# A change to a kernel

A Trainium2 kernel in raw Bass. Each change is traced through the code before it is run; then its result is given, and at the end why.

## The inputs

From the reference program:

~~~python
D_MODEL = 1024
BATCH = 1
SEQ = 512
DEPTH = 1
CHUNK = 64
Q_BLOCK = 128
FOX_HEADS = 8
FOX_HEAD_DIM = 64
FOX_WIDTH = FOX_HEADS * FOX_HEAD_DIM
GLA_HEADS = 4
GLA_KEY_DIM = 128
GLA_VAL_DIM = 256
GLA_QK_WIDTH = GLA_HEADS * GLA_KEY_DIM
GLA_V_WIDTH = GLA_HEADS * GLA_VAL_DIM
GLA_GATE_RANK = 16
GLA_GATE_TEMP = 16.0
GLA_NORM_EPS = 1e-5
PEER_HEADS = 8
PEER_N_KEYS = 128
PEER_N_EXPERTS = PEER_N_KEYS * PEER_N_KEYS
PEER_QUERY_DIM = 256
PEER_HALF = PEER_QUERY_DIM // 2
PEER_TOPK = 16
PEER_TOKEN_BLOCK = 128
ALPHA = (2.0 * DEPTH) ** 0.25
BETA = (8.0 * DEPTH) ** -0.25
LN_EPS = 1e-5
IN_SPLIT_SIZES = (FOX_WIDTH, FOX_WIDTH, FOX_WIDTH, FOX_HEADS,
                  GLA_QK_WIDTH, GLA_QK_WIDTH, GLA_V_WIDTH, GLA_V_WIDTH, GLA_GATE_RANK,
                  D_MODEL, D_MODEL)
IN_WIDTH = sum(IN_SPLIT_SIZES)
IN_SPLIT_POINTS = tuple(int(v) for v in np.cumsum(IN_SPLIT_SIZES)[:-1])
kernel_name = "hybrid_fox_gla_peer_block"
_drawn_inputs = setup_inputs
def setup_inputs(seed: int = 0) -> dict:
    key = jax.random.key(seed)
    ks = jax.random.split(key, 17)
    f32 = jnp.float32
    nrm = lambda k, shape: jax.random.normal(k, shape, f32)
    L = DEPTH
    return {
        "x": nrm(ks[0], (BATCH, SEQ, D_MODEL)),
        "w_in": nrm(ks[1], (L, D_MODEL, IN_WIDTH)) * D_MODEL ** -0.5,
        "fox_f_bias": 3.0 + 0.5 * nrm(ks[2], (L, FOX_HEADS)),
        "gla_gate_up": nrm(ks[3], (L, GLA_GATE_RANK, GLA_QK_WIDTH)) * GLA_GATE_RANK ** -0.5,
        "gla_gate_bias": 0.1 * nrm(ks[4], (L, GLA_QK_WIDTH)),
        "gla_norm_gain": 1.0 + 0.02 * nrm(ks[5], (L, GLA_HEADS, GLA_VAL_DIM)),
        "w_out_fox": nrm(ks[6], (L, FOX_WIDTH, D_MODEL)) * FOX_WIDTH ** -0.5,
        "w_out_gla": nrm(ks[7], (L, GLA_V_WIDTH, D_MODEL)) * GLA_V_WIDTH ** -0.5,
        "w_out": nrm(ks[8], (L, D_MODEL, D_MODEL)) * (D_MODEL ** -0.5 * BETA),
        "ln1_gain": 1.0 + 0.02 * nrm(ks[9], (L, D_MODEL)),
        "ln1_bias": 0.02 * nrm(ks[10], (L, D_MODEL)),
        "peer_w_query": nrm(ks[11], (L, D_MODEL, PEER_HEADS, PEER_QUERY_DIM)) * D_MODEL ** -0.5,
        "peer_sub_keys": nrm(ks[12], (L, PEER_HEADS, 2, PEER_N_KEYS, PEER_HALF)) * PEER_HALF ** -0.5,
        "peer_expert_u": nrm(ks[13], (L, PEER_N_EXPERTS, D_MODEL)) * D_MODEL ** -0.5,
        "peer_expert_v": nrm(ks[14], (L, PEER_N_EXPERTS, D_MODEL)) * BETA,
        "ln2_gain": 1.0 + 0.02 * nrm(ks[15], (L, D_MODEL)),
        "ln2_bias": 0.02 * nrm(ks[16], (L, D_MODEL)),
    }
def setup_inputs(seed=0):
    import zlib
    import numpy as np
    out = dict(_drawn_inputs(seed))
    spreads = {}
    factors = {'gla_norm_gain': 3.729, 'ln2_gain': 2.862, 'ln2_bias': 2.858}
    for name, (base, spread) in spreads.items():
        noise = np.random.default_rng([zlib.crc32(name.encode()), seed]).standard_normal(out[name].shape)
        drawn = base * np.exp(spread * noise) if base else spread * noise
        out[name] = __import__('jax').numpy.asarray(drawn.astype(out[name].dtype))
    for name, factor in factors.items():
        out[name] = (out[name] * factor).astype(out[name].dtype)
    return out
~~~

## The kernel

This version passes the check below. Parts that the changes do not touch are left out, as marked.

~~~python
from contextlib import ExitStack
import concourse.bass as bass
from concourse import mybir
ALU = mybir.AluOpType
ACT = mybir.ActivationFunctionType
AX = mybir.AxisListType
F32 = mybir.dt.float32
F32R = mybir.dt.float32r
BF16 = mybir.dt.bfloat16
U32 = mybir.dt.uint32
P = 128
D = 1024
S = 512
KC = D // P
TB = S // P
CHUNK = 64
NCH = S // CHUNK
FH, FD = 8, 64
GH, GK, GV = 4, 128, 256
GRANK = 16
SMALL = 32 + GRANK
GATE_TEMP = 16.0
PH = 8
NKEY = 128
TOPK = 16
HP = 2 * PH
ALPHA = 2.0 ** 0.25
EPS = 1e-5
NEG = -1e30
NEG_REPLACE = -3.0e38
QW = 1024
RING = 8
STAGE = 4
UNIT = 4
NUNIT = NKEY // UNIT
KIB = 1024
NPICK = PH * TOPK
ND = S - P
DENSE = TB - 1
HEAD_PICKS = TOPK
FILLS = 32
FIRST_FILL = 10
WT = 6
UNITS_HELD = 3
GATHER = 8
TILE_US = 5.44
Q_LATE = 4
Q_SOON = 3
POOL_TILES = 14
FIRST_BEST_US = 11.5
EXP_AT = {6: 0, 19: 1, 33: 2, 48: 3}
Q_SLOTS = 8
SC_SLOTS = 4
WIDE, NARROW = 4, 4
NCAND = WIDE * TOPK + (TOPK - WIDE) * NARROW
CHUNK_PICKS = 8
FIRST_PICK = 6
LAST_PICK = 122
LN_FIRST = 123
TAIL_TILES = 5
WARM = 3
FIRST_BESIDE, BESIDE, FIRST_SCATTER = 10, 2, 14
EARLY_CELLS, PAIR_CELLS, LATE_CELLS = 155, 216, 13
PAIR_FIRST, PAIRS = 56, 32
PAIR_END = PAIR_FIRST + 2 * PAIRS
COMBINE_AT = PAIR_FIRST - 4
HALF = S // 2
HK = KC // 2
def picks_by(v):
    return max(0, min(NPICK, (v - FIRST_PICK + 1) * NPICK // (LAST_PICK - FIRST_PICK + 1)))
def tile_due(cell):
    first = BESIDE * (POOL_TILES - FIRST_BESIDE)
    if cell < EARLY_CELLS:
        return FIRST_SCATTER + max(0, cell - first) * (PAIR_FIRST - FIRST_SCATTER) // (EARLY_CELLS - first)
    return PAIR_END + (cell - EARLY_CELLS - PAIR_CELLS) * 3 // LATE_CELLS
def product_due(cell):
    return (cell - EARLY_CELLS) * 7 * PAIRS // PAIR_CELLS + 1
def product_at(q, part):
    if part <= 1:
        return part if q == 0 else 7 * q - 1 + part
    order = 7 * q + (3, 2, 4, 5).index(part) + 2 if part < 6 else 7 * q + 8
    return order - 2 if part == 6 and q == PAIRS - 1 else order
def on_vector(tile):
    return tile >= POOL_TILES
def build(nc, xT, x, mix_stream, fox_stream, small_w, fox_f_bias, gate_up, gate_bias, gla_gain,
          ln1_gain, ln1_bias, ln2_gain, ln2_bias, keysT, expert_uT, expert_v, out):
    gate_dram = nc.dram_tensor("gate_scratch", [NKEY, P, ND], F32, kind="Internal").ap()
    act_dram = nc.dram_tensor("activation_scratch", [NKEY, P, S], F32, kind="Internal").ap()
    with ExitStack() as ctx:
        origin = (nc.sbuf_base + 127) // 128 * 128
        ctx.enter_context(nc.sbuf_tensor("arena", [P, (411 * KIB // 2 + 128) // 4], F32))
        def at(name, shape, dt, kib):
            return nc.alloc_sbuf_tensor_at(name, shape, dt, offset=origin + int(kib * KIB))
# ... lines 94 to 98 left out
        Q = 112
# ... lines 100 to 140 left out
        cand = at("cand", [P, PH, TOPK * TOPK], F32, Q + 68)
        scat_idx = at("scat_idx", [P, DENSE, NPICK], U32, Q + 76)
        scat_gate = at("scat_gate", [P, DENSE, NPICK], F32, Q + 77.5)
        gat = at("gat", [P, GATHER, D], F32, 80)
        mix_hi = [at(f"mix_hi{j}", [P, HK, HALF], F32R, Q + 20 + 8 * j) for j in range(4)]
# ... lines 146 to 148 left out
        kept = at("kept", [P, 4, HALF], F32, Q + 52)
        gates = [at(f"gates{i}", [P, UNIT, ND], F32, q) for i, q in enumerate((Q + 20, Q + 26, Q + 44))]
        act = [at(f"act{i}", [P, UNIT, ND], F32, q) for i, q in enumerate((Q + 32, Q + 38, Q + 52))]
        wt_hi = at("wt_hi", [P, WT, ND], F32R, Q + 60)
        wt_lo = at("wt_lo", [P, WT, ND], F32R, Q + 69)
        ln_g2 = at("ln_g2", [P, D], F32, 80)
        ln_b2 = at("ln_b2", [P, D], F32, 84)
        E = Q + 80
# ... lines 157 to 177 left out
        ijg = at("ijg", [P, 2, 3, P], F32, E + 7)
        raw_gate = at("raw_gate", [P, NPICK], F32, E + 3)
        cell_no = at("cell_no", [P, NPICK], F32, E + 3.5)
        aidx = at("aidx", [P, NPICK], U32, E + 10)
        zeros = at("zeros", [P, P], F32, E + 13)
        spare = at("spare", [P, P], F32, E + 10.5)
        eidx = at("eidx", [P, NPICK], U32, E + 0.5)
        weight = at("weight", [P, NPICK], F32, E + 1)
        act_out = [at("act_out_a", [P, S], F32, Q + 56), at("act_out_b", [P, S], F32, Q + 58)]
        stats = tiny[:, 0:48]
# ... lines 188 to 197 left out
        f_bias = tiny[0:FH, 224:225]
        g0 = tiny[:, 64:64 + NPICK]
        token = tiny[:, 226:227]
        gsum = tiny[:, 232:240]
        grec = tiny[:, 240:248]
        bank = [ctx.enter_context(nc.psum_tensor(f"bank{i}", [P, 512], F32)) for i in range(8)]
# ... lines 204 to 206 left out
        def sem(name):
            return ctx.enter_context(nc.semaphore(name))
        landed = [sem(f"landed{i}") for i in range(STAGE)]
        hi_done, split_done, quarter_used = sem("hi_done"), sem("split_done"), sem("quarter_used")
        const_made, pool_step = sem("const_made"), sem("pool_step")
        xt_in = [sem(f"xt_in{i}") for i in range(5)]
        small_in, gate_up_in, bias_in, gla_gain_in, gain_in = sem("small_in"), sem("gate_up_in"), sem("bias_in"), sem("gla_gain_in"), sem("gain_in")
        xt_hi, xt_split = sem("xt_hi"), sem("xt_split")
        sel_made, sel_ready = sem("sel_made"), sem("sel_ready")
        small_done, glr_ready, ff_ready, cum_ready = sem("small_done"), sem("glr_ready"), sem("ff_ready"), sem("cum_ready")
        aux_done, proj_evac = sem("aux_done"), sem("proj_evac")
        la_ready, kdec_ready = sem("la_ready"), sem("kdec_ready")
        warm_made = sem("warm_made")
        ind_made, tot_turned, etot_ready = sem("ind_made"), sem("tot_turned"), sem("etot_ready")
        z_parts, later_ready, la_hi_done, la_split = sem("z_parts"), sem("later_ready"), sem("la_hi_done"), sem("la_split")
        fill_done, fill_evac = sem("fill_done"), sem("fill_evac")
        fox_logits, fox_max, fox_exp, fox_norm = sem("fox_logits"), sem("fox_max"), sem("fox_exp"), sem("fox_norm")
        fox_turned, fox_pT, fox_pv, fox_hi, fox_split = sem("fox_turned"), sem("fox_pT"), sem("fox_pv"), sem("fox_hi"), sem("fox_split")
        kv_done, state_done, o_read, o_evac = sem("kv_done"), sem("state_done"), sem("o_read"), sem("o_evac")
        rms_sqrt, silu_ready, o_gated = sem("rms_sqrt"), sem("silu_ready"), sem("o_gated")
        wout_done = sem("wout_done")
        oT_done, oT_hi, oT_split = sem("oT_done"), sem("oT_hi"), sem("oT_split")
        sig_ready, merged, m_hi_done, m_split = sem("sig_ready"), sem("merged"), sem("m_hi_done"), sem("m_split")
        x_in, ln_var, ln_sqrt, x1_ready, acc_ready = sem("x_in"), sem("ln_var"), sem("ln_sqrt"), sem("x1_ready"), sem("acc_ready")
        x1T_done, x1T_hi, x1T_split = sem("x1T_done"), sem("x1T_hi"), sem("x1T_split")
        q_evac, keys_in = sem("q_evac"), sem("keys_in")
        q_part, q_tokens, q_turned = sem("q_part"), sem("q_tokens"), sem("q_turned")
        sc_done, sc_evac, first_done = sem("sc_done"), sem("sc_evac"), sem("first_done")
        best_ready, gate_exp, eidx_ready = sem("best_ready"), sem("gate_exp"), sem("eidx_ready")
        zeros_made, zero_filled, scat_ready = sem("zeros_made"), sem("zero_filled"), sem("scat_ready")
        scattered = [sem(f"scattered{b}") for b in range(DENSE)]
        gathered = [sem(f"gathered{i}") for i in range(GATHER)]
        act_got = [sem(f"act_got{i}") for i in range(NPICK // CHUNK_PICKS)]
        picked, value_split = sem("picked"), sem("value_split")
        act_written = [sem("act_written_a"), sem("act_written_b")]
        gates_in = [sem(f"gates_in{i}") for i in range(UNITS_HELD)]
        act_in = [sem(f"act_in{i}") for i in range(UNITS_HELD)]
        gelu_done, wt_mul, wt_hi_done, wt_done = sem("gelu_done"), sem("wt_mul"), sem("wt_hi_done"), sem("wt_done")
        ffn_done = sem("ffn_done")
        ln2_in, ln2_var, ln2_sqrt, y_ready, y_out = sem("ln2_in"), sem("ln2_var"), sem("ln2_sqrt"), sem("y_ready"), sem("y_out")
        act_step, dve_step = sem("act_step"), sem("dve_step")
        mix_made, mix_rounded, mix_split = sem("mix_made"), sem("mix_rounded"), sem("mix_split")
        sum_made, part_hi, part_done = sem("sum_made"), sem("part_hi"), sem("part_done")
        prod_done, kept_done, joined = sem("prod_done"), sem("kept_done"), sem("joined")
        n_proj = 9 * 4
        first_merge = n_proj
        first_wout = first_merge + 4 * KC
        first_query = first_wout + 8
        first_expert = first_query + HP
        first_value = first_expert + NKEY
        HEADS = [(0, h) for h in range(4)]
        for b in range(DENSE):
            for h in range(4):
                HEADS += [(b, h + 4)] + [(b + 1, h)] * (b + 1 < DENSE)
        CELLS = [(b, h, k) for b, h in HEADS for k in range(h * HEAD_PICKS, (h + 1) * HEAD_PICKS)]
        X_PIECES = [0, 1, 2, 4, 6, 8]
        PT_UNITS = ["fq", "fk", "z", "fv", "sfx", "tot"]
        AUX = ["z", "sfx", "tot"]
        FILL = [("gk", r) for r in range(TB)] + [("gq", r) for r in range(TB)]
        FILL += [(name, r) for name in ("gv0", "gv1", "gg0", "gg1") for r in range(TB)]
        FILL_LAG = 2
        STREAMED = ["fq", "fk", "fv", "gk", "gq", "gv0", "gv1", "gg0", "gg1"]
        first_fill = 4 * STREAMED.index("gk")
        def fill_quarters_used(halves):
            used = 0
            for h in range(halves):
                name, r = FILL[h // 2]
                if name == "gq":
                    used += h % 2
                elif r == TB - 1:
                    used += 2
            return used
        def wait_fill(eng, p):
            name, r = FILL[p]
            if name == "gq":
                eng.wait_ge(quarter_used, first_fill + 4 + r + 1)
            elif r == TB - 1:
                eng.wait_ge(quarter_used, 4 * STREAMED.index(name) + 4)
            else:
                eng.wait_ge(fill_done, sum(q != "gq" and rr < TB - 1 for q, rr in FILL[:p + 1]))
        def fox_at(i):
            c, j = divmod(i, 2 * TB)
            return 2 * c + j % 2, j // 2
        q_bank = [bank[c] for c in range(Q_LATE)] + [bank[4 + c % 2] for c in range(Q_LATE, HP)]
        score_bank = [bank[5 if c == 0 else (6, 1, 2, 3)[c % 4]] for c in range(HP)]
        def score_event(c):
            return c + 1 if c < Q_LATE else c + 2
        def wait_product(eng, name, r):
            if name in AUX:
                eng.wait_ge(aux_done, 4 * AUX.index(name) + r + 1)
            else:
                by_column = name in ("fq", "fk", "gq")
                eng.wait_ge(quarter_used, 4 * STREAMED.index(name) + (r + 1 if by_column else 4))
        def wait_split(eng, n):
            tile = n - first_expert
            if PAIR_FIRST <= tile < PAIR_END:
                eng.wait_ge(part_done, 7 * ((tile - PAIR_FIRST) // 2 + 1))
            elif on_vector(tile):
                eng.wait_ge(value_split, sum(on_vector(k) and not PAIR_FIRST <= k < PAIR_END for k in range(tile + 1)))
            else:
                eng.wait_ge(split_done, n + 1 - sum(on_vector(k) for k in range(tile + 1)))
        def part_slot(q, part):
            group = ((first_expert + PAIR_FIRST) // 4 + q) % 2
            slot = 4 * group + part // 2
            return slot, slice(part % 2 * 512, part % 2 * 512 + 512)
# ... lines 312 to 314 left out
            def load(n, src, width=QW):
                if n >= STAGE:
                    wait_split(sp, n - STAGE)
                sp.dma_start(stage[:, n % STAGE, 0:width], src).then_inc(landed[n % STAGE], 16)
            def load_x(j):
                k = slice(X_PIECES[j], X_PIECES[j + 1])
                sp.dma_start(xT_raw[:, k, :], xT[:, k, :]).then_inc(xt_in[j], 16)
            def zero_fill(f):
                if f == 0:
                    sp.wait_ge(zeros_made, 1)
                u = NKEY * ND // P // FILLS
                cells = gate_dram.rearrange("i j t -> (i j t)").rearrange("(p n c) -> p n c", p=P, c=P)
                sp.dma_start(cells[:, u * f:u * f + u, :],
                             zeros[:].unsqueeze(1).broadcast_to([P, u, P])).then_inc(zero_filled, 16)
# ... lines 329 to 356 left out
        def _(pool):
            steps = [0]
            def step(ins):
                steps[0] += 1
                ins.then_inc(pool_step, 1)
                pool.wait_ge(pool_step, steps[0])
            step(nc.gpsimd.memset(ident[:], 0.0))
            step(nc.gpsimd.memset(ident_b[:], 0.0))
# ... lines 365 to 385 left out
            def split_low(n, slot, width):
                pool.wait_ge(hi_done, n + 1)
                nc.gpsimd.tensor_tensor(w_lo[:, slot, 0:width], stage[:, slot % STAGE, 0:width],
                                        w_hi[:, slot, 0:width], ALU.subtract).then_inc(split_done, 1)
            def make_head_sel():
                step(nc.gpsimd.memset(head_sel_raw[:], 0.0))
                for q in range(4):
                    ins = nc.gpsimd.affine_select(out=head_sel_raw[:], in_=head_sel_raw[:], compare_op=ALU.not_equal,
                                                  fill=-1.0, base=-32 * q, pattern=[[-1, FH], [0, P]], channel_multiplier=1)
                    if q < 3:
                        step(ins)
                ins.then_inc(sel_made, 1)
            for n in range(1, first_expert):
                if n == 1:
                    pool.wait_ge(split_done, 1)
                    pool.wait_ge(xt_split, KC)
                if n == 6:
                    make_head_sel()
                if n == first_query:
                    pool.wait_ge(x1_ready, TB - 1)
                fox = first_merge <= n < first_wout and (n - first_merge) % 4 == 3
                split_low(n, n % RING, 512 if fox else QW)
            acts = act_dram.rearrange("i j (t o) -> (i j t) o", o=1)
            rows = expert_v.rearrange("e p c -> (e p) c")
            def gather_act(k):
                nc.gpsimd.indirect_dma_start(out=weight[:, k:k + 1], out_offset=None, in_=acts,
                                             in_offset=bass.IndirectOffsetOnAxis(ap=aidx[:, k:k + 1], axis=0)
                                             ).then_inc(act_got[k // CHUNK_PICKS], 16)
            def gather_row(k):
                if k >= GATHER:
                    pool.wait_ge(picked, 2 * (k - GATHER + 1))
                nc.gpsimd.indirect_dma_start(out=gat[:, k % GATHER, :], out_offset=None, in_=rows,
                                             in_offset=bass.IndirectOffsetOnAxis(ap=eidx[:, k:k + 1], axis=0)
                                             ).then_inc(gathered[k % GATHER], 16)
            gate_cells = gate_dram.rearrange("i j (t o) -> (i j t) o", o=1)
            def scatter(cell):
                b, h, k = CELLS[cell]
                if k % HEAD_PICKS == 0:
                    pool.wait_ge(scat_ready, PH * b + h + 1)
                    if h >= 1:
                        pool.wait_ge(scattered[b], 16 * HEAD_PICKS * h)
                nc.gpsimd.indirect_dma_start(out=gate_cells,
                                             out_offset=bass.IndirectOffsetOnAxis(ap=scat_idx[:, b, k:k + 1], axis=0),
                                             in_=scat_gate[:, b, k:k + 1], in_offset=None).then_inc(scattered[b], 16)
            sent = 0
            for tile in range(POOL_TILES):
                split_low(first_expert + tile, (first_expert + tile) % RING, QW)
                if tile == FIRST_BESIDE:
                    pool.wait_ge(zero_filled, 16 * FILLS)
                if tile >= FIRST_BESIDE:
                    for _ in range(BESIDE):
                        scatter(sent)
                        sent += 1
            for cell in range(sent, NPICK * DENSE):
                if EARLY_CELLS <= cell < EARLY_CELLS + PAIR_CELLS:
                    pool.wait_ge(prod_done, product_due(cell))
                elif tile_due(cell) > tile_due(cell - 1):
                    pool.wait_ge(quarter_used, first_expert + tile_due(cell))
                scatter(cell)
            pool.wait_ge(eidx_ready, 1)
            pool.wait_ge(quarter_used, first_value)
            for k in range(4):
                gather_row(k)
            for parity in range(2):
                pool.wait_ge(act_written[parity], 16 * NKEY // 2)
            for k in range(CHUNK_PICKS):
                gather_act(k)
            acts_due = CHUNK_PICKS
            for k in range(4, NPICK):
                gather_row(k)
                while acts_due < min(NPICK, 2 * k, k + 2 * CHUNK_PICKS):
                    gather_act(acts_due)
                    acts_due += 1
        @block.tensor
        def _(pe):
            mm, tr = nc.tensor.matmul, nc.tensor.transpose
            def mm3(dst, l_hi, l_lo, r_hi, r_lo, first, last, used_before=0):
                ins = mm(dst, l_lo, r_hi, start=first, stop=False)
                if used_before:
                    ins.then_inc(quarter_used, used_before)
                mm(dst, l_hi, r_lo, start=False, stop=False)
                return mm(dst, l_hi, r_hi, start=False, stop=last)
            quarter = [0]
            def columns(dst, a_hi, a_lo, kc=KC):
                n = quarter[0]
                pe.wait_ge(split_done, n + 1)
                s = n % RING
                for k in range(kc):
                    c = slice(k * P, (k + 1) * P)
                    ins = mm3(dst, w_hi[:, s, c], w_lo[:, s, c], a_hi[:, k, :], a_lo[:, k, :], k == 0, k == kc - 1)
                quarter[0] += 1
                return ins.then_inc(quarter_used, 1)
# ... lines 478 to 510 left out
            ins.then_inc(small_done, 1)
            for u, name in enumerate(PT_UNITS):
                b = bank[4 * (u % 2):4 * (u % 2) + 4]
                if u == 1:
# ... lines 515 to 540 left out
            NS = FH * TB
# ... lines 542 to 577 left out
            def logits(i):
                h, qb = fox_at(i)
                c, w = h // 2, (qb + 1) * P
                pair = [(fox_bank[a], slice(64 * a, 64 * a + 64), h + a) for a in range(2)]
                for L, r, head in pair:
                    mm(L[:, 0:w], fqT[r, c, qb * P:w], fkT[r, c, 0:w], start=True, stop=False)
                for L, r, head in pair:
                    mm(L[:, 0:w], head_sel[r, head, :], cum_parts[r, 0:w], start=False, stop=False)
                for L, r, head in pair:
                    mm(L[:, qb * P:w], ident_b[:], mask_b[:], start=False, stop=True).then_inc(fox_logits, 1)
            def turn_probs(s):
                h, qb = fox_at(s)
                pe.wait_ge(fox_norm, s + 1)
                if s >= 2:
                    pe.wait_ge(fox_pT, s - 1)
                for kb in range(qb + 1):
                    ins = tr(bank[3 + s % 2][:, kb * P:(kb + 1) * P], probs[:, s % 4, kb * P:(kb + 1) * P], ident[:])
                ins.then_inc(fox_turned, 1)
# ... lines 596 to 609 left out
            for i in range(0, NS + 4, 2):
# ... lines 611 to 624 left out
                if i == 2:
                    pe.wait_ge(proj_evac, 4 * len(PT_UNITS))
                    for h in range(GH):
                        ins = tr(bank[6][:, NCH * h:NCH * h + NCH], tot_rows[:, h * GK:(h + 1) * GK], ident[0:NCH, 0:NCH])
# ... lines 629 to 634 left out
            for slot in range(NCH + 2):
# ... lines 636 to 649 left out
                if r >= 1:
# ... lines 651 to 653 left out
                    for h in pair:
                        pe.wait_ge(state_done, 2 * (GH * t + h + 1))
                        for a in range(2):
                            mm(o_bank[t % 2][h // 2][CHUNK * a:CHUNK * (a + 1), (h % 2) * GV:(h % 2 + 1) * GV],
                               gqT[:, h, (2 * t + a) * CHUNK:(2 * t + a + 1) * CHUNK], state[:, a, h, :],
                               start=True, stop=True).then_inc(o_read, 1)
            for i in range(2 * 5 * TB, 2 * len(FILL)):
                fill(i)
            quarter[0] += 24
# ... lines 663 to 680 left out
            def turn_x1(t):
                pe.wait_ge(x1_ready, t + 1)
                for half in range(2):
                    for j in range(4):
                        k = 4 * half + j
                        ins = tr(bank[2 * t + half][:, j * P:(j + 1) * P], x1[:, t, k * P:(k + 1) * P], ident[:])
                    ins.then_inc(x1T_done, 1)
            def out_part(t, half, k):
                n = first_wout + 4 * half + k // 2
                r, c = slice(t * P, (t + 1) * P), slice(k % 2 * 512, k % 2 * 512 + 512)
                return mm3(bank[2 * t + half][:], m_hi[:, k, r], m_lo_parts[k // 4][:, k % 4, r],
                           w_hi[:, n % RING, c], w_lo[:, n % RING, c], k == 0, k == KC - 1)
# ... lines 693 to 712 left out
            def key_scores(c, blocks):
                ts = range(TB) if blocks is None else range(blocks)
                for t in ts:
                    ins = mm(score_bank[c][:, t * P:(t + 1) * P], qT[:, c % Q_SLOTS, t * P:(t + 1) * P], keys[:, c, :],
                             start=True, stop=True)
                ins.then_inc(sc_done, 1)
# ... lines 719 to 732 left out
            for j in range(Q_SOON):
                key_scores(j, DENSE)
            pe.wait_ge(x1T_split, 2 * TB)
            slots = slice(first_query % RING, first_query % RING + Q_LATE)
# ... lines 737 to 742 left out
            for c in range(Q_LATE, HP):
# ... lines 744 to 748 left out
                if c == Q_LATE:
# ... lines 750 to 754 left out
                    for j in range(Q_SOON, Q_LATE):
                        key_scores(j, DENSE)
                else:
                    if c == Q_LATE + 1:
                        pe.wait_ge(q_evac, Q_LATE + 2)
                        for j in range(Q_LATE):
                            ins = mm(bank[7][:, j * P:(j + 1) * P], qT[:, j, DENSE * P:S], keys[:, j, :], start=True, stop=True)
                        ins.then_inc(sc_done, 1)
                    pe.wait_ge(q_evac, c + (c > Q_LATE + 1))
                    pe.wait_ge(sc_evac, score_event(c - 1 - Q_LATE))
                    key_scores(c - 1, None)
            pe.wait_ge(q_evac, HP + 1)
            pe.wait_ge(sc_evac, score_event(HP - 1 - Q_LATE))
            key_scores(HP - 1, None)
            def score_tile(tile):
                n = first_expert + tile
                s = n % RING
                wait_split(pe, n)
                if tile >= 2:
                    pe.wait_ge(gelu_done, tile - 1)
                for c in range(KC):
                    w = slice(c * P, (c + 1) * P)
                    ins = mm3(bank[tile % 2][:], w_hi[:, s, w], w_lo[:, s, w], x_hi[:, c, :], x_lo[:, c, :],
                              c == 0, c == KC - 1, 2 if tile == PAIR_END and c == 0 else 0)
                ins.then_inc(quarter_used, 1)
# ... lines 780 to 797 left out
            def first_products(q):
                if q >= 2:
                    pe.wait_ge(gelu_done, PAIR_FIRST + 2 * (q - 1))
                product(q, 0, chain_bank[q % 2], True)
                if q >= 2:
                    pe.wait_ge(joined, 3 * (q - 2) + 2)
                product(q, 1, last_bank[q % 2], True)
# ... lines 805 to 827 left out
            def value_part(v, b, half):
                n = first_value + v
                s, w = n % RING, v % WT
                r, c = slice((b - 1) * P, b * P), slice(half * 512, half * 512 + 512)
                return mm3(bank[2 * b + half][:], wt_hi[:, w, r], wt_lo[:, w, r], w_hi[:, s, c], w_lo[:, s, c],
                           v == 0, v == NKEY - 1)
# ... lines 834 to 849 left out
        def _(sc):
            act_f = nc.scalar.activation
            steps = [0]
            def step(ins):
                steps[0] += 1
                ins.then_inc(act_step, 1)
                sc.wait_ge(act_step, steps[0])
            next_hi = [0]
            def round_quarter(n, slot, width, land, free):
                sc.wait_ge(landed[slot % STAGE], land)
                if free is not None:
                    sc.wait_ge(quarter_used, free)
                act_f(w_hi[:, slot, 0:width], stage[:, slot % STAGE, 0:width], ACT.Copy).then_inc(hi_done, 1)
            def ahead(n):
                for m in range(next_hi[0], n + 1):
                    fox = first_merge <= m < first_wout and (m - first_merge) % 4 == 3
                    tile = m - first_expert
                    free = m - RING + 1 if m >= RING else None
                    if PAIR_FIRST <= tile < PAIR_END:
                        continue
# ... lines 870 to 894 left out
            act_f(logf2[:], logf2[:], ACT.Ln, bias=1.0).then_inc(ff_ready, 1)
            for u, name in enumerate(PT_UNITS):
                if name == "z":
                    sc.wait_ge(sel_made, 1)
# ... lines 899 to 901 left out
                for r in range(4):
                    if name == "tot" and r > 0:
                        continue
                    b = bank[4 * (u % 2) + r]
                    seen = 4 * sum(x not in AUX for x in PT_UNITS[:u])
                    if name != "sfx" or r >= 2:
                        ahead(seen + 5 + (r if name in ("fq", "fk") else 0 if name in AUX else 3))
# ... lines 909 to 938 left out
            NS = FH * TB
            def evac_fill(p):
                name, r = FILL[p]
                wait_fill(sc, p)
                if name == "gq":
                    act_f(gqT[:, r, :], fill_bank[p][:], ACT.Copy, scale=GK ** -0.5).then_inc(fill_evac, 1)
                elif name == "gg0":
                    act_f(silu_a[:, r, :], fill_bank[p][:], ACT.Silu).then_inc(fill_evac, 1)
                else:
                    c = 512 * (name == "gv1")
                    if p == 2 * TB:
                        sc.wait_ge(xt_split, KC)
                    act_f(gv[:, r, c:c + 512], fill_bank[p][:], ACT.Copy).then_inc(fill_evac, 1)
# ... lines 952 to 1004 left out
            def round_merged(d):
                sc.wait_ge(merged, d + 1)
                act_f(m_hi[:, d, :], sig_b[:, d % 2, :], ACT.Copy).then_inc(m_hi_done, 1)
# ... lines 1008 to 1029 left out
            def round_x1(t):
                for half in range(2):
                    sc.wait_ge(x1T_done, 2 * t + half + 1)
                    act_f(x_hi[:, 4 * half:4 * half + 4, t * P:(t + 1) * P],
                          bank[2 * t + half][:].rearrange("p (k t) -> p k t", k=4), ACT.Copy).then_inc(x1T_hi, 1)
# ... lines 1035 to 1043 left out
            def evac_scores(e):
                sc.wait_ge(sc_done, e)
                if e <= Q_LATE:
                    act_f(score[:, e - 1, 0:DENSE, :], score_bank[e - 1][:, 0:ND].rearrange("p (t n) -> p t n", t=DENSE),
                          ACT.Copy).then_inc(sc_evac, 1)
                elif e == Q_LATE + 1:
                    act_f(score[:, :, DENSE, :], bank[7][:].rearrange("p (c n) -> p c n", c=Q_LATE),
                          ACT.Copy).then_inc(sc_evac, 1)
                else:
# ... lines 1053 to 1067 left out
            for c in range(Q_LATE, HP):
                ahead(first_query + c + 5)
                if c == Q_LATE + 1:
                    sc.wait_ge(q_turned, 1)
                    act_f(qT[:, 0:Q_LATE, DENSE * P:S], bank[0][:, 0:Q_LATE * P].rearrange("p (c n) -> p c n", c=Q_LATE),
                          ACT.Copy).then_inc(q_evac, 1)
                    for e in range(Q_SOON + 1, Q_LATE + 1):
# ... lines 1075 to 1077 left out
                sc.wait_ge(quarter_used, first_query + c + 1)
                if c >= Q_SLOTS:
                    sc.wait_ge(sc_done, score_event(c - Q_SLOTS) if c >= Q_SLOTS + Q_LATE else Q_LATE + 1)
                act_f(qT[:, c % Q_SLOTS, :], q_bank[c][:], ACT.Copy).then_inc(q_evac, 1)
                if c == Q_LATE + 1:
                    evac_scores(Q_LATE + 1)
            ahead(first_expert + 3)
            evac_scores(score_event(HP - 2))
            evac_scores(score_event(HP - 1))
            def exp_gates(t):
                sc.wait_ge(best_ready, t + 1)
                act_f(ijg[:, t % 2, 2, :], ijg[:, t % 2, 2, :], ACT.Exp).then_inc(gate_exp, 1)
            def gelu_tile(t):
                sc.wait_ge(quarter_used, first_expert + t + 1)
                if t >= 2:
                    sc.wait_ge(act_written[t % 2], 16 * (t // 2))
                act_f(act_out[t % 2][:], bank[t % 2][:], ACT.Gelu).then_inc(gelu_done, 1)
            def store_tile(t):
                sc.wait_ge(gelu_done, t + 1)
                sc.dma_start(act_dram[t], act_out[t % 2][:]).then_inc(act_written[t % 2], 16)
            def load_acts(u):
                for parity in range(2):
                    sc.wait_ge(act_written[parity], 16 * (2 * u + 2))
                sc.dma_start(act[u % UNITS_HELD][:], act_dram[UNIT * u:UNIT * u + UNIT, :, 0:ND].rearrange("c p t -> p c t")
                             ).then_inc(act_in[u % UNITS_HELD], 16)
            def load_gates(u):
                if u == 0:
                    for b in range(DENSE):
                        sc.wait_ge(scattered[b], 16 * NPICK)
                sc.dma_start(gates[u % UNITS_HELD][:], gate_dram[UNIT * u:UNIT * u + UNIT].rearrange("c p t -> p c t")
                             ).then_inc(gates_in[u % UNITS_HELD], 16)
            def round_weight(v):
                sc.wait_ge(wt_mul, v + 1)
                if v >= WT:
                    sc.wait_ge(quarter_used, first_value + v - WT + 1)
                act_f(wt_hi[:, v % WT, :], act[v // UNIT % UNITS_HELD][:, v % UNIT, :], ACT.Copy).then_inc(wt_hi_done, 1)
            def round_part(q, part):
                n = first_expert + PAIR_FIRST + 2 * q + (part == 6)
                slot, half = part_slot(q, part)
                if q >= 2:
                    sc.wait_ge(prod_done, product_at(q - 2, part) + 1)
                else:
                    sc.wait_ge(quarter_used, first_expert + PAIR_FIRST - 4 + 4 * q)
                if part in (0, 2, 6):
                    sc.wait_ge(landed[n % STAGE], 16 * (n // STAGE + 1))
                    src = stage[:, n % STAGE, 0:512] if part == 0 else stage[:, n % STAGE, 512:1024]
                else:
                    made = (1, 3, 4, 5).index(part)
                    sc.wait_ge(sum_made, 4 * q + made + 1)
                    src = w_sum[:, q % 2, made, :]
                act_f(w_hi[:, slot, half], src, ACT.Copy).then_inc(part_hi, 1)
            def keep(q, which):
                part, b = ((0, bank[2 + q % 2]), (1, bank[6 + q % 2]), (3, bank[2 + q % 2]), (5, bank[2 + q % 2]))[which]
                sc.wait_ge(prod_done, product_at(q, part) + 1)
                if q >= 1:
                    sc.wait_ge(joined, 3 * (q - 1) + (1, 3, 2, 3)[which])
                act_f(kept[:, which, :], b[:, 0:HALF], ACT.Copy).then_inc(kept_done, 1)
            def gelu_first(q):
                sc.wait_ge(joined, 3 * q + 2)
                act_f(act_out[0][:], act_out[0][:], ACT.Gelu).then_inc(gelu_done, 1)
            def gelu_second(q):
                t = PAIR_FIRST + 2 * q + 1
                sc.wait_ge(prod_done, product_at(q, 6) + 1)
                sc.wait_ge(act_written[1], 16 * (t // 2))
                act_f(act_out[1][:, 0:HALF], bank[2 + q % 2][:, 0:HALF], ACT.Gelu)
                sc.wait_ge(joined, 3 * q + 3)
                act_f(act_out[1][:, HALF:S], act_out[1][:, HALF:S], ACT.Gelu).then_inc(gelu_done, 1)
# ... lines 1145 to 1197 left out
            for half in range(2):
                act_f(bank[half][:], x1[:, DENSE, half * 512:half * 512 + 512], ACT.Copy, scale=ALPHA).then_inc(acc_ready, 1)
            def normalize(t):
                sc.wait_ge(ln2_var, t + 1)
                act_f(sd[:, t:t + 1], mv[:, t, 1:2], ACT.Sqrt, bias=eps_col).then_inc(ln2_sqrt, 1)
            for v in range(1, NKEY):
# ... lines 1204 to 1210 left out
                if v == LN_FIRST:
                    sc.wait_ge(picked, 2 * NPICK)
                    sc.dma_start(ln_g2[:], ln2_gain.broadcast_to([P, D])).then_inc(ln2_in, 16)
                    sc.dma_start(ln_b2[:], ln2_bias.broadcast_to([P, D])).then_inc(ln2_in, 16)
# ... lines 1215 to 1219 left out
        def _(dve):
            v = nc.vector
            steps = [0]
            def step(ins):
                steps[0] += 1
                ins.then_inc(dve_step, 1)
                dve.wait_ge(dve_step, steps[0])
# ... lines 1227 to 1265 left out
            NS = FH * TB
            for i in range(NS + 5):
# ... lines 1268 to 1276 left out
                if i % 2 == 1 and i < NS:
                    for s in (i - 1, i):
                        w = (fox_at(s)[1] + 1) * P
                        dve.wait_ge(fox_exp, s + 1)
                        step(v.reciprocal(recips[:, s:s + 1], psums[:, s:s + 1]))
                        v.tensor_scalar(probs[:, s % 4, 0:w], probs[:, s % 4, 0:w], recips[:, s:s + 1], None,
                                        ALU.mult).then_inc(fox_norm, 1)
                if i >= 5 and (i - 5) % 8 == 7:
# ... lines 1285 to 1287 left out
            def scale_block(t):
                if t == 0:
                    dve.wait_ge(gla_gain_in, 16)
                dve.wait_ge(rms_sqrt, t + 1)
                step(v.reciprocal(rs[:, 4 * t:4 * t + 4], rs[:, 4 * t:4 * t + 4]))
                for h in range(GH):
                    c = slice(h * GV, (h + 1) * GV)
                    ins = v.scalar_tensor_tensor(out=o[:, t, c], in0=o[:, t, c], scalar=rs[:, 4 * t + h:4 * t + h + 1],
                                                 in1=gla_gain_sb[:, c], op0=ALU.mult, op1=ALU.mult)
                return ins
# ... lines 1298 to 1330 left out
            def split_merged(d):
                dve.wait_ge(m_hi_done, d + 1)
                v.tensor_tensor(m_lo_parts[d // 4][:, d % 4, :], sig_b[:, d % 2, :], m_hi[:, d, :],
                                ALU.subtract).then_inc(m_split, 1)
# ... lines 1335 to 1344 left out
            def norm_stats(src, t):
                for half in range(2):
                    ins = v.bn_stats(stats[:, 12 * t + 6 * half:12 * t + 6 * half + 6], src[:, half * 512:half * 512 + 512])
                step(ins)
                return v.bn_aggr(mv[:, t, :], stats[:, 12 * t:12 * t + 12])
            def norm_apply(src, t, gain, bias, var, sqrt, done, parts=1):
                dve.wait_ge(var, t + 1)
                v.scalar_tensor_tensor(out=src, in0=src, scalar=mv[:, t, 0:1], in1=gain[:],
                                       op0=ALU.subtract, op1=ALU.mult)
                dve.wait_ge(sqrt, t + 1)
                step(v.reciprocal(sd[:, t:t + 1], sd[:, t:t + 1]))
                for part in range(parts):
                    c = slice(part * D // parts, (part + 1) * D // parts)
                    v.scalar_tensor_tensor(out=src[:, c], in0=src[:, c], scalar=sd[:, t:t + 1], in1=bias[:, c],
                                           op0=ALU.mult, op1=ALU.add).then_inc(done, 1)
            def split_x1(t):
                for half in range(2):
                    dve.wait_ge(x1T_hi, 2 * t + half + 1)
                    k = slice(4 * half, 4 * half + 4)
                    v.tensor_tensor(x_lo[:, k, t * P:(t + 1) * P], bank[2 * t + half][:].rearrange("p (k t) -> p k t", k=4),
                                    x_hi[:, k, t * P:(t + 1) * P], ALU.subtract).then_inc(x1T_split, 1)
# ... lines 1366 to 1384 left out
            def add_pick(k):
                dve.wait_ge(gathered[k % GATHER], 16 * (k // GATHER + 1))
                for half in range(2):
                    c = slice(half * 512, half * 512 + 512)
                    if k >= 1:
                        dve.wait_ge(picked, 2 * k - 1 + half)
                    v.scalar_tensor_tensor(out=acc0[:, c] if k == NPICK - 1 else bank[half][:], in0=gat[:, k % GATHER, c],
                                           scalar=weight[:, k:k + 1], in1=bank[half][:],
                                           op0=ALU.mult, op1=ALU.add).then_inc(picked, 1)
            def weigh_picks(c):
                r = slice(c * CHUNK_PICKS, (c + 1) * CHUNK_PICKS)
                dve.wait_ge(act_got[c], 16 * CHUNK_PICKS)
                step(v.tensor_tensor(weight[:, r], weight[:, r], g0[:, r], ALU.mult))
            clock, next_split = [FIRST_BEST_US], [POOL_TILES]
            def split_value(tile):
                n = first_expert + tile
                dve.wait_ge(hi_done, n + 1 - (2 * PAIRS if tile >= PAIR_END else 0))
                v.tensor_tensor(w_lo[:, n % RING, :], stage[:, n % STAGE, :], w_hi[:, n % RING, :],
                                ALU.subtract).then_inc(value_split, 1)
            def passed(us):
                clock[0] += us
                while next_split[0] <= min(clock[0] / TILE_US + 3, PAIR_FIRST - 1):
                    split_value(next_split[0])
                    next_split[0] += 1
                    clock[0] += 1.25
# ... lines 1410 to 1431 left out
            def first_level(e):
                dve.wait_ge(sc_evac, e)
                if e <= Q_LATE:
                    rows = [(e - 1, t) for t in range(DENSE)]
                elif e == Q_LATE + 1:
                    rows = [(c, DENSE) for c in range(Q_LATE)]
                else:
                    rows = [(e - 2, t) for t in range(TB)]
# ... lines 1440 to 1453 left out
            def pair_sums(t):
                v.tensor_copy(top_if[:], top_i[:, t, :, :])
                tv = top_v[:, t, :, :].rearrange("p (h s) k -> p h s k", s=2)
                wide, narrow = [P, PH, WIDE, TOPK], [P, PH, TOPK - WIDE, NARROW]
                split = WIDE * TOPK
                v.tensor_tensor(pairs[:, :, 0:split].rearrange("p h (a b) -> p h a b", a=WIDE),
                                tv[:, :, 0, 0:WIDE].unsqueeze(3).broadcast_to(wide),
                                tv[:, :, 1, :].unsqueeze(2).broadcast_to(wide), ALU.add)
                step(v.tensor_tensor(pairs[:, :, split:NCAND].rearrange("p h (a b) -> p h a b", a=TOPK - WIDE),
                                     tv[:, :, 0, WIDE:TOPK].unsqueeze(3).broadcast_to(narrow),
                                     tv[:, :, 1, 0:NARROW].unsqueeze(2).broadcast_to(narrow), ALU.add))
                passed(2.2)
            def second_level(t):
                top16(best, pos, pairs, PH)
                v.tensor_tensor(ijg[:, t % 2, 2, :].rearrange("p (h k) -> p h k", h=PH), best[:],
                                best[:, :, 0:1].broadcast_to(heads), ALU.subtract).then_inc(best_ready, 1)
            def decode(t):
                v.tensor_scalar(pos_i[:, 0, :, :], pos[:], 4, None, ALU.logical_shift_right)
                step(v.tensor_scalar(pos_i[:, 1, :, :], pos[:], 2, None, ALU.logical_shift_right))
                v.tensor_copy(pos_f[:, 2, :, :], pos[:])
                step(v.tensor_copy(pos_f[:, 0:2, :, :], pos_i[:]))
# ... lines 1475 to 1494 left out
            def finish_gates(t):
                dve.wait_ge(gate_exp, t + 1)
                gx = ijg[:, t % 2, 2, :].rearrange("p (h k) -> p h k", h=PH)
                step(v.tensor_reduce(gsum, gx, AX.X, ALU.add))
                step(v.reciprocal(grec, gsum))
                share = grec.unsqueeze(2).broadcast_to(heads)
                dst = g0 if t == DENSE else raw_gate[:]
                step(v.tensor_tensor(dst.rearrange("p (h k) -> p h k", h=PH), gx, share, ALU.mult))
            def add_earlier_heads(t):
                work = cand[:].rearrange("p h n -> p (h n)")
                for h in range(1, PH):
                    n, own = h * TOPK, slice(h * TOPK, (h + 1) * TOPK)
                    grid = [P, TOPK, n]
                    same = work[:, 0:TOPK * n].rearrange("p (k l) -> p k l", k=TOPK)
                    step(v.tensor_tensor(same, spare[:, own].unsqueeze(2).broadcast_to(grid),
                                         spare[:, 0:n].unsqueeze(1).broadcast_to(grid), ALU.is_equal))
                    step(v.tensor_tensor(same, same, raw_gate[:, 0:n].unsqueeze(1).broadcast_to(grid), ALU.mult))
                    step(v.tensor_reduce(weight[:, own], same, AX.X, ALU.add))
                    v.tensor_tensor(scat_gate[:, t, own], raw_gate[:, own], weight[:, own], ALU.add).then_inc(scat_ready, 1)
                    passed(0.4 + 0.85 * h)
            def cells(dst, t, width):
                step(v.tensor_scalar(cell_no[:], spare[:], float(width), float(t * P), ALU.mult, ALU.add))
                step(v.tensor_scalar(cell_no[:], cell_no[:], token[:], None, ALU.add))
                return v.tensor_copy(dst, cell_no[:])
            def expert_numbers(t):
                step(v.scalar_tensor_tensor(out=spare[:], in0=ijg[:, t % 2, 0, :], scalar=float(NKEY), in1=ijg[:, t % 2, 1, :],
                                            op0=ALU.mult, op1=ALU.add))
# ... lines 1522 to 1524 left out
            for t in range(TB):
# ... lines 1526 to 1529 left out
                finish_gates(t)
                if t < DENSE:
                    step(cells(scat_idx[:, t, :], t, ND))
                    v.tensor_copy(scat_gate[:, t, 0:TOPK], raw_gate[:, 0:TOPK]).then_inc(scat_ready, 1)
                    add_earlier_heads(t)
                else:
# ... lines 1536 to 1538 left out
            def combine_tokens():
                low, high = slice(0, HALF), slice(HALF, S)
                for j, (ks, ts) in enumerate(((slice(0, HK), low), (slice(0, HK), high), (slice(HK, KC), high), (slice(HK, KC), low))):
                    ins = v.tensor_tensor(x_part[j][:], x_hi[:, ks, ts], x_lo[:, ks, ts], ALU.add)
                    if j == 3:
# ... lines 1544 to 1552 left out
            def weight_sums(q):
                n = first_expert + PAIR_FIRST + 2 * q
                a, b = stage[:, n % STAGE, :], stage[:, (n + 1) % STAGE, :]
                sums = w_sum[:, q % 2, :, :]
                dve.wait_ge(landed[n % STAGE], 16 * (n // STAGE + 1))
                dve.wait_ge(landed[(n + 1) % STAGE], 16 * ((n + 1) // STAGE + 1))
                v.tensor_tensor(sums[:, 0, :], b[:, 0:512], b[:, 512:1024], ALU.add).then_inc(sum_made, 1)
                dve.wait_ge(sum_made, 4 * q + 1)
                v.tensor_tensor(sums[:, 1, :], sums[:, 0, :], a[:, 0:512], ALU.subtract).then_inc(sum_made, 1)
                dve.wait_ge(sum_made, 4 * q + 2)
                v.tensor_tensor(sums[:, 2, :], a[:, 512:1024], sums[:, 1, :], ALU.subtract).then_inc(sum_made, 1)
                v.tensor_tensor(sums[:, 3, :], a[:, 0:512], b[:, 0:512], ALU.subtract).then_inc(sum_made, 1)
            def part_low(q, part):
                n = first_expert + PAIR_FIRST + 2 * q + (part == 6)
                slot, half = part_slot(q, part)
                if part in (0, 2, 6):
                    src = stage[:, n % STAGE, 0:512] if part == 0 else stage[:, n % STAGE, 512:1024]
                else:
                    src = w_sum[:, q % 2, (1, 3, 4, 5).index(part), :]
                dve.wait_ge(part_hi, 7 * q + part + 1)
                v.tensor_tensor(w_lo[:, slot, half], src, w_hi[:, slot, half], ALU.subtract).then_inc(part_done, 1)
# ... lines 1574 to 1617 left out
            def weigh(w):
                u, k = divmod(w, UNIT)
                if k == 0:
                    dve.wait_ge(gates_in[u % UNITS_HELD], 16 * (u // UNITS_HELD + 1))
                    dve.wait_ge(act_in[u % UNITS_HELD], 16 * (u // UNITS_HELD + 1))
                a = act[u % UNITS_HELD][:, k, :]
                v.tensor_tensor(a, a, gates[u % UNITS_HELD][:, k, :], ALU.mult).then_inc(wt_mul, 1)
            def weight_low(w):
                dve.wait_ge(wt_hi_done, w + 1)
                v.tensor_tensor(wt_lo[:, w % WT, :], act[w // UNIT % UNITS_HELD][:, w % UNIT, :], wt_hi[:, w % WT, :],
                                ALU.subtract).then_inc(wt_done, 1)
# ... lines 1629 to 1632 left out
            for w in range(NKEY):
# ... lines 1634 to 1644 left out
                if w == LN_FIRST:
                    dve.wait_ge(picked, 2 * NPICK)
                    norm_stats(acc0[:], 0).then_inc(ln2_var, 1)
                if w == LN_FIRST + 2:
# ... lines 1649 to 1660 left out
def kernel(**inputs):
# ... lines 1662 to 1664 left out
    def of(name):
        return np.ascontiguousarray(inputs[name])[0]
    x = of("x")
    w_in = of("w_in")
    widths = [512, 512, 512, FH, GH * GK, GH * GK, D, D, GRANK, D, D]
    at = [sum(widths[:i]) for i in range(len(widths))]
    fq, fk, fv, ff, gq, gk, gv, gg, glr, mga, mgb = [w_in[:, a:a + n] for a, n in zip(at, widths)]
    def columns(w, c):
        k = w.shape[0] // P
        return w[:, c * P:(c + 1) * P].reshape(k, P, P).transpose(1, 0, 2).reshape(P, k * P)
    def rows(w, half, q):
        return w[2 * P * q:2 * P * (q + 1), 512 * half:512 * half + 512].reshape(2, P, 512).transpose(1, 0, 2).reshape(P, 1024)
# ... lines 1677 to 1686 left out
    arrays = {
# ... lines 1688 to 1691 left out
        "small_w": np.concatenate([ff, ff, ff, ff, glr], axis=1).reshape(KC, P, SMALL).transpose(1, 0, 2),
        "fox_f_bias": of("fox_f_bias")[None],
        "gate_up": of("gla_gate_up"),
        "gate_bias": of("gla_gate_bias")[None],
# ... lines 1696 to 1704 left out
    args = {k: nc.dram_tensor(f"in_{k}", a.shape, mybir.dt.from_np(a.dtype), kind="ExternalInput").ap()
            for k, a in arrays.items()}
    out = nc.dram_tensor("out_0", (S, D), F32, kind="ExternalOutput").ap()
# ... lines 1708 to 1711 left out
~~~

## The check

Each version is built for the chip and then run in the instruction-level simulator with its race detector on. The run must end, and the outputs must be finite and agree with the reference within bounds. A version can fail by a data race, a semaphore race, a deadlock, NaN or inf, wrong values, a read of memory that it has not written, or a refusal by the build. The simulator fills memory that was never written with NaN and refuses most reads of bytes that still belong to an earlier tile.

## Change 1, to the kernel above

~~~diff
--- before.py
+++ after.py
@@ -60,6 +60,7 @@
 TAIL_TILES = 5
 WARM = 3
 FIRST_BESIDE, BESIDE, FIRST_SCATTER = 10, 2, 14
+IN_FLIGHT = 3
 EARLY_CELLS, PAIR_CELLS, LATE_CELLS = 155, 216, 13
 PAIR_FIRST, PAIRS = 56, 32
 PAIR_END = PAIR_FIRST + 2 * PAIRS
@@ -418,8 +419,12 @@
                                              in_offset=bass.IndirectOffsetOnAxis(ap=eidx[:, k:k + 1], axis=0)
                                              ).then_inc(gathered[k % GATHER], 16)
             gate_cells = gate_dram.rearrange("i j (t o) -> (i j t) o", o=1)
+            in_block = [sum(x[0] == c[0] for x in CELLS[:i + 1]) for i, c in enumerate(CELLS)]
             def scatter(cell):
                 b, h, k = CELLS[cell]
+                if cell >= IN_FLIGHT:
+                    earlier = cell - IN_FLIGHT
+                    pool.wait_ge(scattered[CELLS[earlier][0]], 16 * in_block[earlier])
                 if k % HEAD_PICKS == 0:
                     pool.wait_ge(scat_ready, PH * b + h + 1)
                     if h >= 1:
~~~

### Trace

1. The diff, hunk by hunk.
 - Hunk 1 adds the Python constant `IN_FLIGHT = 3`. It touches no buffer.
 - Hunk 2 adds the list `in_block`, giving for each cell its running count within its block `b`.
 - Hunk 2 also adds, on the GPSIMD queue at the head of `scatter(cell)`, a wait on `scattered[CELLS[cell-3][0]]` for 16 times that count. It touches the three `scattered` semaphores. No tensor, bank, shape or index changes.

2. Are the Python names sound? `CELLS` is built in `build` before the engine blocks. `HEADS` has 4 + 8 + 8 + 4 = 24 entries, so `CELLS` has 24 x 16 = 384 entries, equal to `NPICK * DENSE`. The `x`, `c` and `i` in the comprehension are local to it, so the kernel argument `x` is not overwritten. The index `cell - IN_FLIGHT` runs from 0 to 380. Nothing here stops the build.

3. What do the counts look like?
 - Cells 0..63 are block 0, heads 0..3, so `in_block[0]` = 1 and `in_block[63]` = 64.
 - Cells 64..79 are (0,4) with counts 65..80. Cells 80..95 are (1,0) with counts 1..16.
 - Cell 383 looks back to cell 380, block 2, head 7, k = 124. Its count is 125, so the wait is for 2000.

 The final total per block is 16 x 128 = 2048, which `load_gates` expects as `16 * NPICK`. The increments themselves are unchanged.

4. Can the new wait hang? At cell 3 the wait is `scattered[0] >= 16`, and cells 0, 1 and 2 are already issued. At cell 83 it is `scattered[1] >= 16`, with cell 80 issued. At cell 383 it is `scattered[2] >= 2000`, with 127 scatters of block 2 issued, worth 2032. Every waited DMA was issued earlier on the same queue and has its own `.then_inc(scattered[b], 16)`, so each target is reached. There is no cycle: these DMAs depend on no later Pool instruction.

5. Which increments can meet the wait at cell 3?
 - `scatter(0)`, `scatter(1)` and `scatter(2)` each run `.then_inc(scattered[b], 16)` with b = 0.
 - Between them stands only the wait at k = 0, `pool.wait_ge(scat_ready, PH * b + h + 1)`. Nothing makes scatter 1 wait for scatter 0.
 - All three can therefore be in flight, and together they bring the semaphore to 48.

 The new wait asks for 16. That value can come from scatter 0, 1 or 2, or from a mixture of partial +1 posts from several engines.

6. Does the shared GPSIMD queue order these completions? The Trainium skill, under DMA bandwidth and descriptors, says that a DMA's increment is made of separate posts by up to 16 engines. It adds that when two DMAs in flight share one semaphore, a wait for 16·(k+1) can pass before DMA k has landed. It prescribes one semaphore per slot in flight. Issue order on the queue therefore does not close the question.

7. Does an older wait separate them? The existing line is `pool.wait_ge(scattered[b], 16 * HEAD_PICKS * h)` at `k % HEAD_PICKS == 0`. At cell 16 it asks for 256 after exactly 16 scatters of block 0, so it equals everything issued and only one set of increments can meet it. The new wait at cell 16 asks for 16 x 14 = 224, while cells 14 and 15 may still be pending. At cell 17 the new target is 240, and the older wait at cell 16 already secured 256, so that one is harmless. Cell 18 asks for 256, equally harmless. Cell 19 asks for 272 with cells 16, 17 and 18 possibly in flight, worth 304 in all, so it is ambiguous again.

8. Middle trip: cell 83 waits `scattered[1] >= 16` with cells 80, 81 and 82 in flight on `scattered[1]`. The ambiguity is the same. Neighbouring `gathered[k % GATHER]` is one semaphore per slot, and `act_got` is awaited only at the full `16 * CHUNK_PICKS`. Neither pattern resembles the new partial target.

9. Is any data endangered? The scatters read `scat_idx` and `scat_gate`, guarded by `scat_ready`. The head-boundary waits keep their full totals, and so does `load_gates`. The new wait only throttles issue, so the gate values should be the same. Repeated indices across heads remain ordered by the older wait. The finding concerns the semaphore alone.

10. Weighing: no deadlock, bounds, build or value fault appears. The wait at cell 3 for 16 out of a possible 48 on one semaphore can be met by different unordered increments. It is reached on every schedule, at tile 11, since tile 10 issues cells 0 and 1 and tile 11 begins with cell 2 and then cell 3. The forecast is a semaphore race at that wait, with a pass only if the detector credits same-queue completion order.

Verdict before the run: it fails with a semaphore race (chance of passing: 9 in 100).

### Result

The version failed with a semaphore race.

~~~text
SemaphoreRace: Pool (I-1178) waits for semaphore $187 scattered0 >= 16, which can be met by Pool (I-1167) (incremented it to 16) and also by Pool (I-1175) (incremented it to 48): on hardware the wait may pass after either.
~~~

## Why change 1 failed

Another version passed the same check. Against the failing version:

~~~diff
--- before.py
+++ after.py
@@ -235,7 +235,7 @@
         sc_done, sc_evac, first_done = sem("sc_done"), sem("sc_evac"), sem("first_done")
         best_ready, gate_exp, eidx_ready = sem("best_ready"), sem("gate_exp"), sem("eidx_ready")
         zeros_made, zero_filled, scat_ready = sem("zeros_made"), sem("zero_filled"), sem("scat_ready")
-        scattered = [sem(f"scattered{b}") for b in range(DENSE)]
+        scattered = [sem(f"scattered{i}") for i in range(IN_FLIGHT)]
         gathered = [sem(f"gathered{i}") for i in range(GATHER)]
         act_got = [sem(f"act_got{i}") for i in range(NPICK // CHUNK_PICKS)]
         picked, value_split = sem("picked"), sem("value_split")
@@ -419,19 +419,18 @@
                                              in_offset=bass.IndirectOffsetOnAxis(ap=eidx[:, k:k + 1], axis=0)
                                              ).then_inc(gathered[k % GATHER], 16)
             gate_cells = gate_dram.rearrange("i j (t o) -> (i j t) o", o=1)
-            in_block = [sum(x[0] == c[0] for x in CELLS[:i + 1]) for i, c in enumerate(CELLS)]
             def scatter(cell):
                 b, h, k = CELLS[cell]
                 if cell >= IN_FLIGHT:
-                    earlier = cell - IN_FLIGHT
-                    pool.wait_ge(scattered[CELLS[earlier][0]], 16 * in_block[earlier])
+                    pool.wait_ge(scattered[cell % IN_FLIGHT], 16 * (cell // IN_FLIGHT))
                 if k % HEAD_PICKS == 0:
                     pool.wait_ge(scat_ready, PH * b + h + 1)
-                    if h >= 1:
-                        pool.wait_ge(scattered[b], 16 * HEAD_PICKS * h)
+                    if h >= 1 and CELLS[cell - 1][0] == b:
+                        for i in range(1, IN_FLIGHT):
+                            pool.wait_ge(scattered[(cell - i) % IN_FLIGHT], 16 * ((cell - i) // IN_FLIGHT + 1))
                 nc.gpsimd.indirect_dma_start(out=gate_cells,
                                              out_offset=bass.IndirectOffsetOnAxis(ap=scat_idx[:, b, k:k + 1], axis=0),
-                                             in_=scat_gate[:, b, k:k + 1], in_offset=None).then_inc(scattered[b], 16)
+                                             in_=scat_gate[:, b, k:k + 1], in_offset=None).then_inc(scattered[cell % IN_FLIGHT], 16)
             sent = 0
             for tile in range(POOL_TILES):
                 split_low(first_expert + tile, (first_expert + tile) % RING, QW)
@@ -1107,8 +1106,8 @@
                              ).then_inc(act_in[u % UNITS_HELD], 16)
             def load_gates(u):
                 if u == 0:
-                    for b in range(DENSE):
-                        sc.wait_ge(scattered[b], 16 * NPICK)
+                    for i in range(IN_FLIGHT):
+                        sc.wait_ge(scattered[i], 16 * len(range(i, NPICK * DENSE, IN_FLIGHT)))
                 sc.dma_start(gates[u % UNITS_HELD][:], gate_dram[UNIT * u:UNIT * u + UNIT].rearrange("c p t -> p c t")
                              ).then_inc(gates_in[u % UNITS_HELD], 16)
             def round_weight(v):
~~~

At the start of `scatter(cell)` the change waits on `scattered[CELLS[earlier][0]]` for `16 * in_block[earlier]`. At cell 3 that is `scattered0 >= 16`. Scatters 0, 1 and 2 all end in `.then_inc(scattered[b], 16)` with b = 0, and no wait between them is on a scatter, so their increments reach 48 in no fixed order. The message shows this: 16 by one instruction, 48 by another. That these are scatters 0 and 2 is likely, since the ids name no cell.

The deciding rule is in the message and in the Trainium skill on DMA: with DMAs in flight sharing a semaphore, a partial count does not say which has landed. The passing kernel waited only for full totals, `16 * HEAD_PICKS * h` and `16 * NPICK`.

The repair's `scattered[cell % IN_FLIGHT]` leaves one DMA in flight per semaphore, so `16 * (cell // IN_FLIGHT)` has one source. That cures it. Head boundaries wait for the other two slots where the previous cell is of the same block, and `load_gates` waits for each slot's 128 increments.

On a chip the wait may indeed pass early, but by the code it guards no data: the full-total waits remained in the failing version. The harm is limited to a loose throttle (not run).

The trace in hindsight. The forecast was right, by the right cause. Step 5 decided it, with step 6 supplying the rule for DMAs that share a semaphore. A false step is step 5: "Between them stands only the wait at k = 0". That wait comes before scatter 0; between scatters 1 and 2 stands `split_low` of tile 11, with its `hi_done` wait. It waits for no scatter, so the finding holds. The recounts agree: 384 cells, 224 at cell 16, 272 against 304 at cell 19, 2000 against 2032 at cell 383. The result settles the doubt in step 10: the detector does not credit same-queue completion order for these DMAs.

To carry over. When a change limits the DMAs in flight by waiting for a partial count, check that no later DMA already issued increments the same semaphore, unless it is ordered after the increments that the wait counts; use one semaphore per slot in flight, or wait for the full issued total.
